# A change to a kernel

A Trainium2 kernel in raw Bass. Each change is traced through the code before it is run; then its result is given, and at the end why.

## The inputs

From the reference program:

~~~python
D_MODEL = 1024
BATCH = 1
SEQ = 512
DEPTH = 1
CONV_W = D_MODEL // 2
N_HEADS = 8
HEAD_DIM = (D_MODEL - CONV_W) // N_HEADS
ATTN_W = N_HEADS * HEAD_DIM
IN_COLS = 3 * CONV_W + 3 * ATTN_W
CONV_K = 3
D_FF = 2816
PLE_DIM = 256
DILATED_PAIRS = ((128, 1), (512, 4), (2048, 16))
BLOCK = 128
EPS = 1e-6
MIX_WIDTH = D_MODEL
A_HEADS = 4
A_DV = MIX_WIDTH // 2 // A_HEADS
A_DK = A_DV // 2
B_HEADS = 4
B_DV = MIX_WIDTH // 2 // B_HEADS
B_DK = B_DV // 2
A_QK = A_HEADS * A_DK
A_V = A_HEADS * A_DV
B_QK = B_HEADS * B_DK
B_V = B_HEADS * B_DV
GLA_RANK = 16
GLA_GATE_TEMP = 16.0
CONV_W_2 = 3
CHUNK = 64
IN_WIDTHS = (2 * A_QK, A_V, A_V, 4 * A_HEADS, B_QK, B_QK, B_V, B_V, 2 * GLA_RANK)
IN_COLS_2 = 2 * A_QK + A_V + A_V + 4 * A_HEADS + B_QK + B_QK + B_V + B_V + 2 * GLA_RANK
_drawn_inputs = setup_inputs
def setup_inputs(seed=0):
    out = dict(first_inputs(seed))
    for name, value in second_inputs(seed + 1).items():
        if name != "x":
            out[name + "_2"] = value
    return out
def setup_inputs(seed=0):
    import zlib
    import numpy as np
    out = dict(_drawn_inputs(seed))
    spreads = {}
    factors = {'conv_b': 7.12,
     'ffn_conv_b': 8.0,
     'g_ple': 6.096,
     'mlstm_conv_b_2': 4.954,
     'mlstm_norm_2': 3.201,
     'gla_b_2': 34.865,
     'ffn_conv_b_2': 6.084,
     'gla_norm_2': 5.644}
    for name, (base, spread) in spreads.items():
        noise = np.random.default_rng([zlib.crc32(name.encode()), seed]).standard_normal(out[name].shape)
        drawn = base * np.exp(spread * noise) if base else spread * noise
        out[name] = __import__('jax').numpy.asarray(drawn.astype(out[name].dtype))
    for name, factor in factors.items():
        out[name] = (out[name] * factor).astype(out[name].dtype)
    return out
~~~

## The kernel

This version passes the check below. Parts that the changes do not touch are left out, as marked.

~~~python
from contextlib import ExitStack
import concourse.bass as bass
from concourse import mybir
F32 = mybir.dt.float32
F32R = mybir.dt.float32r
ALU = mybir.AluOpType
ACT = mybir.ActivationFunctionType
P = 128
T = 512
NT = T // P
D = 1024
DK = D // P
# ... lines 13 to 18 left out
H2 = 4
DV = 128
# ... lines 21 to 37 left out
NPRM = _param_columns()
class Stage:
    def __init__(self, sem, base):
        self.sem = sem
        self.base = base
UNITS = {}
def _unit_table():
# ... lines 45 to 51 stand in the diff
    return at
NU = _unit_table()
DOWN_TILES = (6, 6, 5, 5)
FB = 3
WB = 4
def tokens(j, n=1):
    return slice(j * P, (j + n) * P)
def build(nc, dram, out):
    ctx = ExitStack()
    with ctx:
# ... lines 62 to 70 left out
        KB = 1024
# ... lines 72 to 86 left out
        SQ = put("SQ", [P, 2, T], F32)
        RS = put("RS", [P, T], F32)
        PRM = put("PRM", [P, NPRM], F32)
        CST = put("CST", [P, 3, P], F32)
        COL = put("COL", [P, 256], F32)
        VA_at = base[0]
        VA = put("VA", [P, NT, H2, DV + 1], F32)
        STK = put("STK", [P, T], F32)
        SEL = put("SEL", [P, 8 * P], F32)
        NEG = put("NEG", [P, 2, P], F32)
        assert base[0] <= nc.sbuf_usable_end, (base[0], nc.sbuf_usable_end)
        IDENT, INVD, BONE = (CST[:, i, :] for i in range(3))
# ... lines 99 to 116 left out
        GH = put("GH", [P, DK, T], F32R, S_at)
        GL = put("GL", [P, DK, T], F32R, S_at + 16 * KB)
        R = S_at + 32 * KB
        VB = put("VB", [P, NT, CW], F32, R)
        YB = put("YB", [P, H2, T], F32, R + 8 * KB)
        AO = put("AO", [P, NT, CW], F32, R + 16 * KB)
        KQT = put("KQT", [P, 2, 2, T], F32, R + 24 * KB)
        XG = put("XG", [P, 2, T], F32, R + 32 * KB)
        SAB = put("SAB", [P, 2, 2, T], F32, R + 32 * KB)
# ... lines 126 to 132 left out
        NUM = put("NUM", [P, 2 * NT, DV + 1], F32, A_at + 17 * KB)
        YM = put("YM", [P, H2, T], F32, R + 24 * KB)
        ROWS = put("ROWS", [P, 4, T], F32, VA_at)
        WT = put("WT", [P, 2, 2, T], F32, R + 36 * KB)
# ... lines 137 to 142 stand in the diff
        def prm(name, i=0, rows=slice(0, P)):
            return PRM[rows, PCOLS[name] + i:PCOLS[name] + i + 1]
        def at(t, i, j=0, per=1):
            return t[:, per * i + j, :]
# ... lines 147 to 149 left out
        def ge(eng, s, v, more=0):
            if isinstance(s, Stage):
                s, more = s.sem, more + s.base
            eng.wait_ge(s, v + more)
        def wait(eng, s, i, per, v):
            if per * i + v > 0:
# ... lines 156 to 165 stand in the diff
        ROW = tuple(ROWS[0:8, i, :] for i in range(4))
        MROWS = (PAD[0:8, 1, 0:T], SQ[0:8, 0, :])
        EPS_C, EPS64_C, ONE_C = prm("eps", 0), prm("eps", 1), prm("eps", 2)
# ... lines 169 to 171 left out
        s_used = sem("s_used")
# ... lines 173 to 180 left out
        ALL = ("mix", "ffn", "ple", "mix2", "post", "ffn2", "fpost")
        SPLIT = tuple(n for n in ALL if n not in ("post", "fpost"))
# ... lines 183 to 186 left out
        s_gh, s_gl = stages("gh", SPLIT, DK), stages("gl", SPLIT, DK)
        s_sq, s_acc = stages("sq", ALL, DK), stages("acc", ALL, DK)
        s_ms, s_sd, s_rs = stages("ms", ALL, 1), stages("sd", ALL, 1), stages("rs", ALL, 1)
        s_z, s_zsq, s_hms, s_hsd, s_qk = (sem(f"s_{w}") for w in ("z", "zsq", "hms", "hsd", "qk"))
        s_v, s_rc, s_rcd = sem("s_v"), sem("s_rc"), sem("s_rcd")
# ... lines 192 to 199 left out
            FS["ffn"][w], FS["ffn2"][w] = Stage(s_chunk, 0), Stage(s_chunk, FC)
        s_pin, s_ph, s_pl, s_pgt, s_sg, s_pm, s_ppj, s_pp = (
            sem(f"s_{w}") for w in ("pin", "ph", "pl", "pgt", "sg", "pm", "ppj", "pp"))
# ... lines 203 to 208 stand in the diff
        s_ybr = sem("s_ybr")
        s_y2p = sem("s_y2p")
        STAB = (TMP[:, 2:4, :], STB)
# ... lines 212 to 216 left out
        (s_sel, s_row, s_rw8, s_gabs, s_stk, s_stt, s_cols, s_dup, s_msk, s_gpr, s_lax, s_la, s_xg, s_lm) = (
            sem(f"s_{w}") for w in ("sel", "row", "rw8", "gabs", "stk", "stt", "cols", "dup", "msk", "gpr", "lax",
                                      "la", "xg", "lm"))
        s_vb, s_aof, s_dd, s_ee, s_lv, s_gs, s_gb, s_sad, s_sao, s_go, s_oc, s_ybq = (
            sem(f"s_{w}") for w in ("vb", "aof", "dd", "ee", "lv", "gs", "gb", "sad", "sao", "go", "oc", "ybq"))
        s_apad, s_a1, s_a3, s_aqk, s_br, s_va, s_zero = (
            sem(f"s_{w}") for w in ("apad", "a1", "a3", "aqk", "br", "va", "zero"))
# ... lines 224 to 234 left out
        def _(sp):
            def load_x(k):
                sp.dma_start(X[:, k:k + 2, :], dram["x"][:, k:k + 2, :]).then_inc(s_xin[k // 2], 16)
            load_x(0)
            sp.dma_start(PRM[:], dram["params"]).then_inc(s_prm, 16)
            for u in range(NU):
# ... lines 241 to 243 left out
                sp.dma_start(RAW[:, slot, 0:width], dram["w"][u, :, 0:width]).then_inc(s_raw[slot], 16)
                if u < 3:
                    load_x(2 * u + 2)
                if u == 0:
                    sp.dma_start(CST[:], dram["consts"]).then_inc(s_cst, 16)
                if u == 3:
                    sp.dma_start(BT[:], dram["bias"]).then_inc(s_bt, 16)
# ... lines 251 to 255 left out
        def _(pool):
# ... lines 257 to 286 left out
            def over_rms(n, mix, done, tiles):
                ge(pool, s_rs[n], 1)
                pool.wait_ge(done, DK)
                for m in tiles:
                    nc.gpsimd.tensor_tensor(mix[:, m, :], mix[:, m, :], RS[:], ALU.mult).then_inc(s_mn, 1)
# ... lines 292 to 295 left out
        def _(pe):
# ... lines 297 to 300 left out
            def ready(u):
                pe.wait_ge(s_split, u + 1)
# ... lines 303 to 311 left out
            def col_unit(u, o, hi, lo, each=None):
                return col_tiles(u, range(DK), range(DK), o, hi, lo, each)
# ... lines 314 to 326 left out
            def row_unit(u, n, hi, lo, banks=4, each=None):
                s = u % NS
                if each is not None:
                    ge(pe, each, 2 * n + 2)
                for t in range(NT):
                    for kk in range(2):
                        k = 2 * n + kk
                        c = slice(kk * T, (kk + 1) * T)
                        ins = mm3(pb[banks + t], hi[:, k, tokens(t)], lo[:, k, tokens(t)], WH[:, s, c], WL[:, s, c],
                                  k == 0, k == DK - 1)
                return ins
# ... lines 338 to 362 left out
            for n in range(4):
                u = UNITS["v"][0] + n
                ready(u)
                if n == 0:
                    ge(pe, s_sd["mix"], 1)
                    pe.wait_ge(s_rcd, 1)
                row_unit(u, n, AH, AL).then_inc(s_used, 1)
# ... lines 370 to 435 left out
            for m in range(WB, DK):
                ready(UNITS["wo"][0] + m)
                ge(pe, s_x["ffn"], m - WB + 1)
                col_unit(UNITS["wo"][0] + m, pb[m % WB], YH, YL).then_inc(s_used, 1)
            def ffn(f, norm, down, free):
                S, u0 = FS[f], UNITS[f][0]
                def chunk(c):
                    for w, s in enumerate((S["pad"], S["up"])):
# ... lines 444 to 446 left out
                        col_unit(u, pb[2 * (c % FB) + w], AH, AL).then_inc(s_used, 1)
# ... lines 448 to 455 left out
                def down_tile(m):
                    k0 = 0
# ... lines 458 to 484 left out
            for m in range(DK):
                u = UNITS["pgate"][0] + m
                ready(u)
                if m == 1:
                    pe.wait_ge(s_pp, DK)
# ... lines 490 to 543 stand in the diff
                    kq = level(3 + m) if m < 6 else KQT[:, p, :, :]
                    for u in range(2):
                        c = slice(j * P + u * HD, j * P + (u + 1) * HD)
                        for hh in range(2):
                            r = slice(hh * HD, (hh + 1) * HD)
                            ins = nc.tensor.matmul(PS[u * HD:(u + 1) * HD, hh, m * HD:(m + 1) * HD],
                                                   kq[r, 0, c], kq[r, 1, c], start=True, stop=True)
# ... lines 551 to 553 left out
                for l, c in ((2, tokens(j)), (1, tokens(j ^ 1)), (0, slice(2 * P, T) if j < 2 else slice(0, 2 * P))):
                    kq = level(l)
# ... lines 556 to 560 left out
            def mix_step(n):
# ... lines 562 to 564 left out
                if j == 0:
                    if p:
                        pe.wait_ge(s_va, NT + 1)
                    else:
                        pe.wait_ge(s_aof, NT)
                for hh in range(2):
                    h = 2 * p + hh
                    for i in range(NT):
                        ins = nc.tensor.matmul(PS[:, 6 + hh, tokens(i)], SAB[:, n % 2, hh, tokens(i)],
# ... lines 574 to 591 stand in the diff
                if m >= 2:
                    pe.wait_ge(s_apad, m - 1)
                col_unit(u, pb[4 + m % 2], GH, GL).then_inc(s_used, 1)
            pe.wait_ge(s_apad, 4)
            pe.wait_ge(s_oc, 1)
            for n in range(4):
                u = UNITS["av"][0] + n
                ready(u)
                row_unit(u, n, GH, GL).then_inc(s_used, 1)
# ... lines 601 to 604 left out
            def stabilisers(h):
                if h == 0:
                    pe.wait_ge(s_zero, 32)
# ... lines 608 to 703 left out
            for m in range(WB, DK):
                ready(u0 + m)
                pe.wait_ge(s_mix, m - WB + 1)
                col_unit(u0 + m, pb[m % WB], YH, YL).then_inc(s_used, 1)
# ... lines 708 to 712 left out
        def _(act):
            n_ac = [0]
            def link(ins):
                n_ac[0] += 1
                ins.then_inc(s_ac, 1)
                act.wait_ge(s_ac, n_ac[0])
# ... lines 719 to 726 left out
            def norm_root(n, bank=6):
                ge(act, s_ms[n], 1)
                A(RS[:], pb[bank], ACT.Sqrt, bias=EPS_C).then_inc(s_sd[n].sem, 1)
            act.wait_ge(s_prm, 16)
            for k in range(DK):
                if k % 2 == 0:
                    act.wait_ge(s_xin[k // 2], 16)
                A(AH[:, k, :], X[:, k, :], ACT.Copy, scale=prm("g_mix", k)).then_inc(s_gh["mix"].sem, 1)
                if k >= 2:
                    ge(act, s_acc["mix"], k - 1)
                A(SQ[:, k % 2, :], X[:, k, :], ACT.Square).then_inc(s_sq["mix"].sem, 1)
            norm_root("mix")
            A(RC, pb[7][:, 0:NT], ACT.Sqrt, bias=EPS_C).then_inc(s_rcd, 1)
# ... lines 740 to 757 left out
            for t in range(NT):
                A(V[:, t, :], pb[4 + t], ACT.Copy, scale=RC[:, t:t + 1]).then_inc(s_v, 1)
# ... lines 760 to 768 left out
            def conv_square(j):
# ... lines 770 to 774 left out
                A(SQ[:, j % 2, :], YC[:, j, :], ACT.Square).then_inc(s_ycsq, 1)
# ... lines 776 to 780 left out
            for n in range(steps + 1):
# ... lines 782 to 786 left out
                if n >= 1:
# ... lines 788 to 792 left out
                    A(PT[:, m % 2, 0:w], pb[4 + m % 2][:, 0:w], ACT.Copy).then_inc(s_ptc, 1)
# ... lines 794 to 803 left out
            A(TMP[:, 3, :], pb[0], ACT.Sqrt, bias=EPS_C, scale=float(D) / CW).then_inc(s_ycsd, 1)
            for j in range(CK):
                act.wait_ge(s_yn, j + 1)
                A(YH[:, j, :], SC[:, j % 2, :], ACT.Copy).then_inc(s_ynh, 1)
            act.wait_ge(s_yt, 1)
            act.wait_ge(s_yl, CK)
            for b in range(CK):
                A(YH[:, CK + b, :], pb[4 + b], ACT.Copy, scale=prm("g_oa", b)).then_inc(s_yh, 1)
# ... lines 812 to 815 left out
            def ffn(f, norm, func, down):
                S = FS[f]
                norm_root(norm)
                def chunk(i, j):
# ... lines 820 to 826 left out
                    A(at(SH, i, j, 2), TMP[:, 2 + j, :], ACT.Copy).then_inc(S["sh"].sem, 1)
# ... lines 828 to 831 left out
                if f == "ffn":
                    ge(act, S["sl"], FC)
                    act.dma_start(PIN[:], dram["p"]).then_inc(s_pin, 16)
                    act.wait_ge(s_pin, 16)
                    for q in range(2):
                        A(PH[:, q, :], PIN[:, q, :], ACT.Copy).then_inc(s_ph, 1)
                def tile(i, j):
                    if f == "ffn":
                        norm_tile("ple", "g_ple", i, 2, j, AH)
                    else:
                        wait(act, s_used, i, 8, u0 + 4 * (j + 1))
                        norm_tile("fpost", None, i, 2, j, None, x=pb[4 + j], split=False)
                        A(at(MIX2, i, j, 2), pb[4 + j], ACT.Copy, scale=prm_at("fpost2", 0, i, 2, j)
# ... lines 845 to 848 left out
            for m in range(DK):
                if m % 4 == 3:
                    act.wait_ge(s_used, UNITS["pproj"][0] + m // 4 + 1)
                else:
                    act.wait_ge(s_ppj, m - m // 4 + 1)
# ... lines 854 to 860 stand in the diff
                    A(SG[:, m, :], TMP[:, m % 2, :], ACT.Sigmoid).then_inc(s_sg, 1)
                if m >= 2:
                    norm_tile("mix2", "pre2", (m - 2) // 2, 2, m % 2, GH)
# ... lines 864 to 885 stand in the diff
            link(A(ROW[2], ROW[1], ACT.Abs))
            link(A(ROW[2], ROW[2], ACT.Exp, scale=-1.0))
            def stack_rows():
                act.wait_ge(s_gabs, 2)
                for g, src in enumerate((ROW[2], ROW[1], SQ[rows, 1, :], ACC[rows, :])):
                    ins = A(STK[32 * g:32 * g + 8, :], src, ACT.Copy)
# ... lines 892 to 904 stand in the diff
                g, b = NL * p + l, (BIG + SMALL)[l]
                act.wait_ge(s_dd, g + 1)
                d = DIST[p][l % 2].rearrange("p d (n s w) -> p d n s w", s=2, w=b)
                A(d[:, :, :, 0, :], d[:, :, :, 0, :], ACT.Exp, scale=-1.0 / 16.0)
                A(d[:, :, :, 1, :], d[:, :, :, 1, :], ACT.Exp, scale=1.0 / 16.0).then_inc(s_ee, 1)
            def conv_first_tap(m):
                dst = (AQ if m < 2 else AK)[:, m % 2, :]
                act.wait_ge(s_apad, m + 1)
                A(dst, PAD[:, 0, 0:T], ACT.Identity, bias=prm("mcb", m), scale=prm("mcw", m)).then_inc(s_a1, 1)
# ... lines 914 to 917 left out
            def heads_out(p):
                act.wait_ge(s_go, NT * (p + 1))
                act.wait_ge(s_lv, NL * (p + 1))
                A(YB[:, 2 * p:2 * p + 2, :], PS[:, 6:8, :], ACT.Copy).then_inc(s_oc, 1)
            def far_copied(n):
                act.wait_ge(s_gb, n + 1)
                if n >= 2:
                    act.wait_ge(s_go, n - 1)
                A(SAB[:, n % 2, :, :], PS[:, 2:4, :], ACT.Copy).then_inc(s_sao, 1)
            for l in range(NL):
                decay_step(0, l)
            act.wait_ge(s_used, UNITS["ao"][0] + 4)
# ... lines 930 to 940 stand in the diff
                for m in taps.get(l, ()):
# ... lines 942 to 953 stand in the diff
            def high_gated(heads):
                for m in heads:
                    act.wait_ge(s_yg, m + 1)
                    A(YH[:, H2 + m, :], BR[:, m, :], ACT.Copy).then_inc(s_y2h, 1)
            def high_turned(heads):
                for m in heads:
                    act.wait_ge(s_y2t, H2 + m + 1)
                    A(YH[:, m, :], pb[TBANK[H2 + m]], ACT.Copy, scale=prm("mnorm", m)).then_inc(s_y2h, 1)
            def stabilisers_copied(h):
# ... lines 963 to 967 left out
                for d in range(2):
                    A(STAB[h % 2][:, d, :], pb[d], ACT.Copy).then_inc(s_bcc, 1)
# ... lines 970 to 976 left out
            for n in range(NT * H2 + 1):
                if n < NT * H2:
# ... lines 979 to 981 left out
                    for d in range(2):
# ... lines 983 to 987 left out
                        A(WT[:, n % 2, d, tokens(j)], WT[:, n % 2, d, tokens(j)], ACT.Exp).then_inc(s_w, 1)
# ... lines 989 to 1001 left out
                if n == 3 * H2 + 1:
# ... lines 1003 to 1006 left out
                    A(MSS[:, 0:3 * NT], MSS[:, 0:3 * NT], ACT.Sqrt, bias=EPS_C, scale=1.0 / DV).then_inc(s_gn, 1)
# ... lines 1008 to 1014 left out
            A(MSS[:, 3 * NT:], MSS[:, 3 * NT:], ACT.Sqrt, bias=EPS_C, scale=1.0 / DV).then_inc(s_gn, 1)
            high_turned(range(3, 4))
            for m in range(DK):
                act.wait_ge(s_used, UNITS["wo2"][0] + m + 1)
                norm_tile("post", None, m // 2, 2, m % 2, None, x=pb[m % WB], split=False)
                A(MIX[:, m, :], pb[m % WB], ACT.Copy, scale=prm("post2", m)).then_inc(s_mix, 1)
# ... lines 1021 to 1025 left out
        def _(dve):
            V_ = nc.vector
            n_vc = [0]
            def link(ins):
                n_vc[0] += 1
                ins.then_inc(s_vc, 1)
                dve.wait_ge(s_vc, n_vc[0])
            def low(n, gain, i, per, j, hi, lo):
                wait(dve, s_gh[n], i, per, j + 1)
                V_.scalar_tensor_tensor(at(lo, i, j, per), at(X, i, j, per), prm_at(gain, 0, i, per, j),
                                        at(hi, i, j, per).bitcast(F32), ALU.mult, ALU.subtract
                                        ).then_inc(s_gl[n].sem, 1)
            def add_square(n, i, per, j):
                wait(dve, s_sq[n], i, per, j + 1)
                if i == 0 and j == 0:
                    V_.tensor_copy(ACC[:], SQ[:, 0, :]).then_inc(s_acc[n].sem, 1)
                else:
                    wait(dve, s_acc[n], i, per, j)
                    V_.tensor_tensor(ACC[:], ACC[:], SQ[:, j % 2, :], ALU.add).then_inc(s_acc[n].sem, 1)
            def norm_reciprocal(n, columns=0):
                ge(dve, s_sd[n], 1)
                V_.reciprocal(RS[:], RS[:]).then_inc(s_rs[n].sem, 1)
                ge(dve, s_rs[n], 1)
                if columns:
                    dve.wait_ge(s_rcd, columns)
# ... lines 1051 to 1058 left out
            def normed(u):
# ... lines 1060 to 1062 left out
                V_.scalar_tensor_tensor((QT if u < CK else KT)[:, u % CK, :], TMP[:, u % 2, :],
                                        prm("qg" if u < CK else "kg"), r, ALU.mult, ALU.mult).then_inc(s_qk, 1)
            for u in range(8):
# ... lines 1066 to 1070 left out
                V_.tensor_tensor(TMP[:, u % 2, :], pb[u % 2], RS[:], ALU.mult).then_inc(s_z, 1)
# ... lines 1072 to 1074 left out
            def conv_c(j):
                dve.wait_ge(s_used, uc + 3 * j + 1)
                V_.tensor_tensor(TMP[:, 0, :], pb[(3 * j) % 2], RS[:], ALU.mult).then_inc(s_cuf, 1)
# ... lines 1078 to 1107 left out
            for n in range(steps + 3):
                if n < steps:
# ... lines 1110 to 1114 left out
                    V_.tensor_tensor_reduce(SC[:, n % 2, 0:w], pb[2 + n % 2][:, 0:w], BT[:, h, T - w:T], 1.0, -3e38,
                                            ALU.add, ALU.max, MX[:, n:n + 1]).then_inc(s_sc, 1)
# ... lines 1117 to 1148 left out
            for m in range(DK):
                dve.wait_ge(s_used, UNITS["wo"][0] + m + 1)
                V_.tensor_tensor(X[:, m, :], X[:, m, :], pb[m % WB], ALU.add).then_inc(s_x["ffn"].sem, 1)
# ... lines 1152 to 1156 left out
            def ffn(f, norm, down):
# ... lines 1158 to 1160 left out
                def up(i, j):
                    wait(dve, s_used, i, 4, u0 + 2 * j + 2)
                    wait(dve, S["sl"], i, 2, j - 1)
                    V_.tensor_tensor(TMP[:, 2 + j, :], pb[2 * ((2 * i + j) % FB) + 1], RS[:], ALU.mult).then_inc(S["up"].sem, 1)
                def chunk(i, j):
                    wait(dve, s_used, i, 4, u0 + 2 * j + 1)
                    wait(dve, S["t3"], i, 2, j - 1)
                    V_.tensor_tensor(PAD[:, j, o:o + T], pb[2 * ((2 * i + j) % FB)], RS[:], ALU.mult).then_inc(S["pad"].sem, 1)
# ... lines 1169 to 1173 left out
                    V_.scalar_tensor_tensor(t, PAD[:, j, 1:T + 1], prm_at("fcw" + sfx, FC, i, 2, j), t,
                                            ALU.mult, ALU.add).then_inc(S["ta"].sem, 1)
                    wait(dve, S["ta"], i, 2, j + 1)
                    V_.scalar_tensor_tensor(t, PAD[:, j, 2:T + 2], prm_at("fcw" + sfx, 2 * FC, i, 2, j), t,
                                            ALU.mult, ALU.add).then_inc(S["t3"].sem, 1)
# ... lines 1179 to 1212 left out
            for m in range(DK + 2):
                if m < DK:
# ... lines 1215 to 1217 left out
                    V_.tensor_tensor(TMP[:, m % 2, :], pb[m % 2], RS[:], ALU.mult).then_inc(s_pgt, 1)
                if 1 <= m <= DK:
# ... lines 1220 to 1223 left out
                    V_.tensor_tensor(X[:, n, :], X[:, n, :], SG[:, n, :], ALU.add).then_inc(s_x["mix2"].sem, 1)
                if m >= 2:
                    g4(m - 2)
            link(V_.memset(PAD[:, :, T + 1:T + 2], 0.0))
# ... lines 1228 to 1238 stand in the diff
                LF, IG, B, BRV = ROW[3], ROW[0], SQ[rows, 1, :], ACC[rows, :]
                CF, CB, MF, MB = ROW[2], ROW[1], *MROWS
                link(V_.scalar_tensor_tensor(LF, ROW[1], 0.0, ROW[2], ALU.min, ALU.subtract))
                V_.tensor_tensor_scan(B, LF, LF, 0.0, ALU.add, ALU.min)
                link(V_.tensor_tensor_scan(BRV[:, ::-1], LF[:, ::-1], LF[:, ::-1], 0.0, ALU.add, ALU.min))
                V_.tensor_tensor(CF, IG, B, ALU.subtract)
                link(V_.tensor_tensor(CB, IG, BRV, ALU.subtract))
                V_.tensor_tensor_scan(MF, CF, CF, 0.0, ALU.max, ALU.max)
# ... lines 1247 to 1283 stand in the diff
                b = (BIG + SMALL)[l]
# ... lines 1285 to 1291 stand in the diff
                own = [list(d.ap[0]), [2 * b, T // (2 * b)], [T + b, 2], [1, b]]
# ... lines 1293 to 1299 stand in the diff
                dve.wait_ge(s_used, UNITS["aqk"][0] + m + 1)
                if m:
                    dve.wait_ge(s_a3, m)
                V_.tensor_tensor(PAD[:, 0, 1:T + 1], pb[4 + m % 2], RS[:], ALU.mult).then_inc(s_apad, 1)
# ... lines 1304 to 1306 left out
                link(V_.scalar_tensor_tensor(dst, PAD[:, 0, 1:T + 1], prm("mcw", 4 + m), dst,
                                             ALU.mult, ALU.add))
                V_.scalar_tensor_tensor(dst, PAD[:, 0, 2:T + 2], prm("mcw", 8 + m), dst,
                                        ALU.mult, ALU.add).then_inc(s_a3, 1)
            masked = TMP[:, 0:2, 0:7 * HD]
            def near_summed(n):
                j = n % NT
                dve.wait_ge(s_gs, n + 1)
                V_.tensor_tensor(masked, PS[:, 0:2, 0:7 * HD],
                                 LM.rearrange("p (o m) -> p o m", o=1).to_broadcast([P, 2, 7 * HD]), ALU.mult
                                 ).then_inc(s_msk, 1)
                dve.wait_ge(s_msk, n + 1)
                dve.wait_ge(s_sao, n + 1)
                for u in range(2):
                    r = slice(u * HD, (u + 1) * HD)
                    ins = V_.tensor_reduce(SAB[r, n % 2, :, j * P + u * HD:j * P + (u + 1) * HD],
                                           masked[r].rearrange("p h (m c) -> p h c m", c=HD),
                                           mybir.AxisListType.X, ALU.add)
                ins.then_inc(s_sad, 1)
                dve.wait_ge(s_sad, n + 1)
            distance(0, 0)
            distance(0, 1)
            for l in range(NL):
# ... lines 1330 to 1343 stand in the diff
            for l in range(NL):
                decayed(1, l)
                if l + 2 < NL:
# ... lines 1347 to 1352 stand in the diff
                link(V_.tensor_tensor(scratch, y[:, h, :], y[:, h, :], ALU.mult))
                return V_.tensor_reduce(sums[:, NT * h:NT * h + NT], scratch.rearrange("p (i c) -> p i c", i=NT),
                                        mybir.AxisListType.X, ALU.add)
            def gated(h):
                for i in range(NT):
                    ins = V_.scalar_tensor_tensor(YM[:, h, tokens(i)], YM[:, h, tokens(i)],
                                                  MSS[:, NT * h + i:NT * h + i + 1], AO[:, i, tokens(h)],
# ... lines 1360 to 1370 left out
            dve.wait_ge(s_zero, 32)
            dve.wait_ge(s_go, 2 * NT)
            def exponents(n):
# ... lines 1374 to 1378 left out
                for d in range(2):
                    c = CG[:, j, d, h + H2 * d:h + H2 * d + 1]
                    V_.scalar_tensor_tensor(WT[:, n % 2, d, tokens(j)], STAB[h % 2][:, d, tokens(j)], c, NEG[:, d, :],
                                            ALU.add, ALU.add).then_inc(s_ad, 1)
# ... lines 1383 to 1410 left out
            def gate_read(m):
                dve.wait_ge(s_used, UNITS["br"][0] + m + 1)
                V_.tensor_tensor(BR[:, m, :], pb[7], RS[:], ALU.mult).then_inc(s_brr, 1)
# ... lines 1414 to 1454 left out
            for m in range(DK):
                dve.wait_ge(s_mn, m + 1)
                V_.tensor_tensor(X[:, m, :], X[:, m, :], MIX[:, m, :], ALU.add).then_inc(s_x["ffn2"].sem, 1)
# ... lines 1458 to 1465 left out
            for m in range(DK):
# ... lines 1467 to 1470 left out
                V_.tensor_tensor(X[:, m, :], X[:, m, :], MIX2[:, m, :], ALU.add).then_inc(s_x["fpost"].sem, 1)
def _masks(np):
# ... lines 1473 to 1479 left out
    log = np.where(seen > 0, np.log(np.maximum(seen, 1)), -1e30)
    slopes = 2.0 ** -(8.0 * np.arange(1, H1 + 1) / H1)
    bias = (log[:, None] - slopes[None, :, None] * np.maximum(dist, 0)[:, None]).astype(np.float32)
# ... lines 1483 to 1494 left out
def _column_units(np, w):
    k, c = w.shape
    return w.reshape(k // P, P, c // P, P).transpose(2, 1, 0, 3).reshape(c // P, P, k)
def _row_units(np, w):
    return w.reshape(4, 2, P, T).transpose(0, 2, 1, 3).reshape(4, P, 2 * T)
# ... lines 1500 to 1508 left out
def _layout(np, a):
# ... lines 1510 to 1512 left out
    conv = np.stack([_column_units(np, x) for x in (cc, cx, cb)], axis=1).reshape(12, P, UW)
    gate_up = lambda x, y: np.stack([_column_units(np, x), _column_units(np, y)], axis=1).reshape(2 * FC, P, UW)
    proj = _column_units(np, g("w_ple_proj")).reshape(2, 4, P, 2 * P).transpose(0, 2, 1, 3).reshape(2, P, UW)
    o = np.cumsum([0, 512, 512, 512, 16, 256, 256, 512, 512, 32])
    aqk, av, ao, ag, bq, bk, bv, br, blr = (w2[:, o[i]:o[i + 1]] for i in range(9))
    small = np.zeros((D, P), w2.dtype)
    small[:, 0:4], small[:, 4:8] = ag[:, 0:4], ag[:, 8:12]
    small[:, 32:36], small[:, 36:40] = ag[:, 4:8], ag[:, 12:16]
    small[:, 64:96] = blr
    ubk, ubq, ubv = _column_units(np, bk), _column_units(np, bq), _row_units(np, bv)
# ... lines 1523 to 1529 stand in the diff
    for d in range(2):
        gw[16 * d:16 * d + 16, :, d] = g("gla_w2_2")[d].reshape(16, 2, P)
    prm = np.zeros((P, NPRM), np.float32)
    def put(name, v, rows=slice(0, P)):
        prm[rows, PCOLS[name]:PCOLS[name] + v.shape[1]] = v
# ... lines 1535 to 1552 left out
def kernel(**inputs):
# ... lines 1554 to 1557 left out
    w, gw, prm = _layout(np, a)
    consts, bias, masks, sel, neg = _masks(np)
# ... lines 1560 to 1564 left out
    dram = {k: nc.dram_tensor(f"in_{k}", v.shape, F32, kind="ExternalInput").ap() for k, v in arrays.items()}
# ... lines 1566 to 1570 left out
~~~

## The check

Each version is built for the chip and then run in the instruction-level simulator with its race detector on. The run must end, and the outputs must be finite and agree with the reference within bounds. A version can fail by a data race, a semaphore race, a deadlock, NaN or inf, wrong values, a read of memory that it has not written, or a refusal by the build. The simulator fills memory that was never written with NaN and refuses most reads of bytes that still belong to an earlier tile.

## Change 1, to the kernel above

~~~diff
--- before.py
+++ after.py
@@ -45,7 +45,7 @@
     at = 0
     for name, n in (("qk", 8), ("v", 4), ("conv", 12), ("wo", 8), ("ffn", 2 * FC), ("down", 32),
                     ("pproj", 2), ("pgate", 8),
-                    ("bva", 2), ("small", 1), ("bvb", 2), ("kq0", 2), ("ao", 4), ("kq1", 2), ("aqk", 4), ("av", 4), ("br", 4),
+                    ("bva", 2), ("small", 1), ("k0", 1), ("bvb", 1), ("q0", 1), ("bvc", 1), ("ao", 4), ("kq1", 2), ("aqk", 4), ("av", 4), ("br", 4),
                     ("wo2", 8), ("ffn2", 2 * FC), ("down2", 32)):
         UNITS[name] = (at, n)
         at += n
@@ -137,6 +137,7 @@
         MIX = put("MIX", [P, DK, T], F32, S_at + 32 * KB)
         MIX2 = put("MIX2", [P, DK, T], F32, A_at)
         PS = ctx.enter_context(nc.psum_tensor("PS", [P, 8, T], F32))
+        CUMP = PS[:, 2:4, :]
         pb = [PS[:, i, :] for i in range(8)]
         def sem(name):
             return ctx.enter_context(nc.semaphore(name))
@@ -156,10 +157,8 @@
                 ge(eng, s, per * i + v)
         CG = COL[:, 0:128].rearrange("p (t g r) -> p t g r", t=NT, g=4)
         BSS, MSS, DN, NRM = COL[:, 128:144], COL[:, 144:160], COL[:, 164:172], COL[:, 172:204]
-        CUM = (XG, YB[:, 2:4, :])
         LOGS = (TMP[:, 0:2, :], AQ[:])
         MINS = (TMP[:, 2:4, :], AK[:])
-        GBANK = (2, 3, 0, 1)
         DIST = ((TMP[:, 2:4, :], AO[:, 0:2, :]), (TMP[:, 2:4, :], KQT[:, 0, :, :]))
         def level(l):
             return LVB[:, l, :, :] if l < 2 else LVS[:, l - 2, :, :]
@@ -203,6 +202,7 @@
         s_gr = sem("s_gr")
         s_gx = sem("s_gx")
         s_gm = sem("s_gm")
+        s_kqc, s_xgc = sem("s_kqc"), sem("s_xgc")
         s_brr, s_bsr, s_ym, s_yg = sem("s_brr"), sem("s_bsr"), sem("s_ym"), sem("s_yg")
         s_ysr = sem("s_ysr")
         s_num = sem("s_num")
@@ -490,54 +490,44 @@
                 if m >= 2:
                     pe.wait_ge(s_pgt, m - 1)
                 col_unit(u, pb[m % 2], AH, AL, s_gl["ple"] if m == 0 else None).then_inc(s_used, 1)
-            def key_query_units(pair, bank):
-                for n in range(2):
-                    u = UNITS[f"kq{pair}"][0] + n
-                    ready(u)
-                    col_unit(u, pb[bank + n], GH, GL).then_inc(s_used, 1)
+            def key_query_unit(name, n, bank):
+                u = UNITS[name][0] + n
+                ready(u)
+                col_unit(u, pb[bank], GH, GL).then_inc(s_used, 1)
             def decay_gates(pair):
-                for n in range(2):
-                    h = 2 * pair + n
-                    nc.tensor.matmul(pb[GBANK[h]], SAB[64:96, 1, 1, h * P:(h + 1) * P], SQ[64:96, 0, :],
+                for d in range(2):
+                    h = 2 * pair + d
+                    nc.tensor.matmul(pb[2 + d], SEL[64:96, h * P:(h + 1) * P], SQ[64:96, 0, :],
                                      start=True, stop=True).then_inc(s_gpr, 1)
+            def value_unit(name, n, k, each=None):
+                u = UNITS[name][0] + n
+                ready(u)
+                row_unit(u, k, GH, GL, each=each).then_inc(s_used, 1)
             ge(pe, s_sd["ple"], 1)
             for n in range(2):
-                u = UNITS["bva"][0] + n
-                ready(u)
-                row_unit(u, n, GH, GL, each=s_gl["mix2"]).then_inc(s_used, 1)
+                value_unit("bva", n, n, s_gl["mix2"])
             u = UNITS["small"][0]
             ready(u)
             pe.wait_ge(s_pgt, DK)
-            col_unit(u, pb[0], GH, GL, s_gl["mix2"]).then_inc(s_used, 1)
+            col_unit(u, pb[1], GH, GL, s_gl["mix2"]).then_inc(s_used, 1)
             statistic("mix2", True, bank=2)
-            for n in range(2, 4):
-                u = UNITS["bvb"][0] + n - 2
-                ready(u)
-                row_unit(u, n, GH, GL).then_inc(s_used, 1)
-                if n == 2:
-                    pe.wait_ge(s_row, 1)
-                    pe.wait_ge(s_sel, 16)
-                    ge(pe, s_sd["mix2"], 1)
-                    pe.wait_ge(s_rcd, 2)
-                    decay_gates(0)
-                    decay_gates(1)
-            pe.wait_ge(s_gr, H2)
-            key_query_units(0, 0)
+            key_query_unit("k0", 0, 0)
+            value_unit("bvb", 0, 2)
+            pe.wait_ge(s_row, 1)
+            pe.wait_ge(s_sel, 16)
+            ge(pe, s_sd["mix2"], 1)
+            pe.wait_ge(s_rcd, 2)
+            decay_gates(0)
+            key_query_unit("q0", 0, 1)
+            value_unit("bvc", 0, 3)
             pe.wait_ge(s_vb, NT)
             for n in range(4):
-                u = UNITS["ao"][0] + n
-                ready(u)
-                row_unit(u, n, GH, GL).then_inc(s_used, 1)
-            pe.wait_ge(s_dup, 2)
-            key_query_units(1, 0)
+                value_unit("ao", n, n)
             def level_step(n):
                 p, j = divmod(n, NT)
                 if j == 0:
                     pe.wait_ge(s_lv, NL * (p + 1))
-                if n == 0:
-                    pe.wait_ge(s_dup, 4)
-                if n == NT:
-                    pe.wait_ge(s_cols, 1)
+                    pe.wait_ge(s_kqc, p + 1)
                 if n:
                     pe.wait_ge(s_msk, n)
                 for m in range(7):
@@ -574,18 +564,24 @@
                                                VB[:, j, h * DV:(h + 1) * DV], start=(i == 0 and j == 0),
                                                stop=(i == NT - 1 and j == NT - 1), skip_group_check=True)
                 ins.then_inc(s_go, 1)
+            def turn_stack():
+                pe.wait_ge(s_stk, 1)
+                for t in range(NT):
+                    ins = nc.tensor.transpose(pb[4][:, tokens(t)], STK[:, tokens(t)], IDENT)
+                ins.then_inc(s_stt, 1)
             def level_steps(p):
                 for j in range(NT + 1):
                     if j < NT:
                         level_step(NT * p + j)
                     if j:
                         mix_step(NT * p + j - 1)
+                    if p and j == 1:
+                        turn_stack()
             level_steps(0)
             pe.wait_ge(s_sao, NT)
-            pe.wait_ge(s_stk, 1)
-            for t in range(NT):
-                ins = nc.tensor.transpose(pb[3][:, tokens(t)], STK[:, tokens(t)], IDENT)
-            ins.then_inc(s_stt, 1)
+            decay_gates(1)
+            key_query_unit("kq1", 0, 0)
+            key_query_unit("kq1", 1, 1)
             for m in range(4):
                 u = UNITS["aqk"][0] + m
                 ready(u)
@@ -854,7 +850,7 @@
                 A(PP[:, m, :], pb[PBANK[m % 4]], ACT.Copy).then_inc(s_pp, 1)
                 if m == 3:
                     norm_root("ple")
-                    act.dma_start(SAB[64:96, 1, 1, :], dram["gla_w"]).then_inc(s_sel, 16)
+                    act.dma_start(SEL[64:96, 0:H2 * P], dram["gla_w"]).then_inc(s_sel, 16)
             for m in range(DK + 2):
                 if m < DK:
                     act.wait_ge(s_pgt, m + 1)
@@ -864,22 +860,21 @@
             norm_root("mix2", 2)
             A(RC, pb[3][:, 0:NT], ACT.Sqrt, bias=EPS_C).then_inc(s_rcd, 1)
             act.dma_start(LM[:], dram["masks"]).then_inc(s_lm, 16)
-            act.dma_start(SEL[:], dram["selectors"]).then_inc(s_zero, 16)
+            act.dma_start(SEL[0:8, :], dram["selectors"][0:8, :]).then_inc(s_zero, 16)
             act.dma_start(NEG[:], dram["negmask"]).then_inc(s_zero, 16)
             def gate_abs(g):
                 act.wait_ge(s_gm, g + 1)
-                A(LOGS[g // 2][:, g % 2, :], pb[GBANK[g]], ACT.Abs, bias=prm("glab", g)).then_inc(s_gr, 1)
+                A(LOGS[g // 2][:, g % 2, :], pb[2 + g % 2], ACT.Abs, bias=prm("glab", g)).then_inc(s_gr, 1)
             def gate_exp(p):
                 act.wait_ge(s_gr, 2 * (p + 1))
                 A(LOGS[p], LOGS[p], ACT.Exp, scale=-1.0).then_inc(s_gx, 1)
             def gate_log(p):
                 act.wait_ge(s_gx, p + 1)
                 A(LOGS[p], LOGS[p], ACT.Ln, bias=ONE_C).then_inc(s_lax, 1)
-            for g in range(H2):
-                gate_abs(g)
+            gate_abs(0)
+            gate_abs(1)
             gate_exp(0)
-            gate_exp(1)
-            act.wait_ge(s_row, 1)
+            gate_log(0)
             rows = slice(0, 8)
             A(ROW[0], SQ[rows, 0, :], ACT.Identity, bias=prm("gib", 0, rows)).then_inc(s_gabs, 1)
             link(A(ROW[1], SQ[32:40, 0, :], ACT.Identity, bias=prm("gfb", 0, slice(32, 40))))
@@ -892,13 +887,18 @@
                 ins.then_inc(s_stk, 1)
             def gate_columns():
                 act.wait_ge(s_stt, 1)
-                link(A(CG, pb[3].rearrange("p (t g r) -> p t g r", t=NT, g=4)[:, :, :, 0:8], ACT.Copy))
+                link(A(CG, pb[4].rearrange("p (t g r) -> p t g r", t=NT, g=4)[:, :, :, 0:8], ACT.Copy))
                 A(CG[:, :, 2:4, :], CG[:, :, 2:4, :], ACT.Exp, scale=-1.0).then_inc(s_cols, 1)
-            gate_log(0)
-            gate_log(1)
-            A(ROW[2], ROW[2], ACT.Ln, bias=ONE_C[rows]).then_inc(s_rw8, 1)
+            def keys_copied(p):
+                act.wait_ge(s_dup, 2 * (p + 1))
+                A(KQT[:, p, :, :], PS[:, 0:2, :], ACT.Copy).then_inc(s_kqc, 1)
+            def sums_copied(p):
+                act.wait_ge(s_xg, 2 * (p + 1))
+                A(CUMP, XG[:], ACT.Copy).then_inc(s_xgc, 1)
+            sums_copied(0)
+            keys_copied(0)
             act.wait_ge(s_rc, 2)
-            act.wait_ge(s_used, UNITS["bvb"][0] + 2)
+            act.wait_ge(s_used, UNITS["bvc"][0] + 1)
             for t in range(NT):
                 A(VB[:, t, :], pb[4 + t], ACT.Copy, scale=RC[:, t:t + 1]).then_inc(s_vb, 1)
             def decay_step(p, l):
@@ -930,11 +930,16 @@
             act.wait_ge(s_lv, NL)
             for t in range(NT):
                 A(AO[:, t, :], pb[4 + t], ACT.Sigmoid, scale=RC[:, t:t + 1]).then_inc(s_aof, 1)
-            stack_rows()
             for n in range(NT):
                 far_copied(n)
+            gate_abs(2)
+            gate_abs(3)
+            gate_exp(1)
+            gate_log(1)
+            A(ROW[2], ROW[2], ACT.Ln, bias=ONE_C[rows]).then_inc(s_rw8, 1)
+            sums_copied(1)
             heads_out(0)
-            gate_columns()
+            keys_copied(1)
             taps = {3: (0,), 6: (1,), 8: (2, 3)}
             for l in range(NL):
                 decay_step(1, l)
@@ -942,12 +947,15 @@
                     conv_first_tap(m)
             for m in range(4):
                 conv_gate(m)
+            stack_rows()
             act.wait_ge(s_used, UNITS["av"][0] + 4)
             for t in range(NT):
                 A(VA[:, t, :, 0:DV], pb[4 + t].rearrange("p (h c) -> p h c", h=H2), ACT.Copy,
                   scale=RC[:, t:t + 1]).then_inc(s_va, 1)
             for n in range(NT, 2 * NT):
                 far_copied(n)
+                if n == NT + 1:
+                    gate_columns()
             heads_out(1)
             act.wait_ge(s_ybq, 1)
             A(BSS, BSS, ACT.Sqrt, bias=EPS_C, scale=1.0 / DV).then_inc(s_gn, 1)
@@ -1228,11 +1236,11 @@
             norm_reciprocal("mix2", 2)
             rows = slice(0, 8)
             dve.wait_ge(s_used, UNITS["small"][0] + 1)
-            V_.tensor_tensor(SQ[:, 0, :], pb[0], RS[:], ALU.mult).then_inc(s_row, 1)
+            V_.tensor_tensor(SQ[:, 0, :], pb[1], RS[:], ALU.mult).then_inc(s_row, 1)
             V_.memset(STK[:], 0.0)
             def gate_low(g):
                 dve.wait_ge(s_gpr, g + 1)
-                V_.tensor_scalar(MINS[g // 2][:, g % 2, :], pb[GBANK[g]], prm("glab", g), 0.0, ALU.add, ALU.min
+                V_.tensor_scalar(MINS[g // 2][:, g % 2, :], pb[2 + g % 2], prm("glab", g), 0.0, ALU.add, ALU.min
                                  ).then_inc(s_gm, 1)
             def gate_rows():
                 dve.wait_ge(s_rw8, 1)
@@ -1247,37 +1255,40 @@
                 link(V_.tensor_tensor_scan(MB[:, ::-1], CB[:, ::-1], CB[:, ::-1], 0.0, ALU.max, ALU.max))
                 V_.tensor_tensor(B, B, MF, ALU.add)
                 V_.tensor_tensor(BRV, BRV, MB, ALU.add).then_inc(s_gabs, 1)
-            def projected(pair, bank):
-                dve.wait_ge(s_used, UNITS[f"kq{pair}"][0] + 1)
-                V_.tensor_tensor(KQT[:, pair, 0, :], pb[bank], RS[:], ALU.mult).then_inc(s_dup, 1)
-                dve.wait_ge(s_used, UNITS[f"kq{pair}"][0] + 2)
-                V_.scalar_tensor_tensor(KQT[:, pair, 1, :], pb[bank + 1], 0.125, RS[:], ALU.mult, ALU.mult
-                                        ).then_inc(s_dup, 1)
+            def key_projected(name, n):
+                dve.wait_ge(s_used, UNITS[name][0] + n + 1)
+                V_.tensor_tensor(pb[0], pb[0], RS[:], ALU.mult).then_inc(s_dup, 1)
+            def query_projected(name, n):
+                dve.wait_ge(s_used, UNITS[name][0] + n + 1)
+                V_.scalar_tensor_tensor(pb[1], pb[1], 0.125, RS[:], ALU.mult, ALU.mult).then_inc(s_dup, 1)
             def cumulated(g):
                 p, d = divmod(g, 2)
                 dve.wait_ge(s_lax, p + 1)
                 dve.wait_ge(s_gm, g + 1)
-                c, low, log = CUM[p][:, d, :], MINS[p][:, d, :], LOGS[p][:, d, :]
+                if p:
+                    dve.wait_ge(s_go, NT)
+                c, low, log = XG[:, d, :], MINS[p][:, d, :], LOGS[p][:, d, :]
                 if d == 0:
                     V_.tensor_tensor_scan(c, low, log, 0.0, ALU.add, ALU.subtract).then_inc(s_xg, 1)
                 else:
                     V_.memset(c[:, 0:1], 0.0)
                     V_.tensor_tensor_scan(c[:, 1:T], low[:, 0:T - 1], log[:, 0:T - 1], 0.0,
                                           ALU.add, ALU.subtract).then_inc(s_xg, 1)
-            for g in range(H2):
-                gate_low(g)
+            key_projected("k0", 0)
+            gate_low(0)
+            gate_low(1)
             cumulated(0)
             cumulated(1)
-            projected(0, 0)
+            query_projected("q0", 0)
             dve.wait_ge(s_lm, 16)
             def distance(p, l):
                 b = (BIG + SMALL)[l]
                 if l == 0:
-                    dve.wait_ge(s_xg, 2 * (p + 1))
+                    dve.wait_ge(s_xgc, p + 1)
                 if l >= 2:
                     dve.wait_ge(s_lv, NL * p + l - 1)
-                x = CUM[p].rearrange("p d (n w) -> p (d n) w", w=2 * b)
-                ref = x[:, :, b - 1:b].to_broadcast([P, T // b, 2 * b])
+                x = XG.rearrange("p d (n w) -> p (d n) w", w=2 * b)
+                ref = CUMP.rearrange("p d (n w) -> p (d n) w", w=2 * b)[:, :, b - 1:b].to_broadcast([P, T // b, 2 * b])
                 V_.tensor_tensor(DIST[p][l % 2].rearrange("p d (n w) -> p (d n) w", w=2 * b), x, ref,
                                  ALU.subtract).then_inc(s_dd, 1)
             def decayed(p, l):
@@ -1285,7 +1296,7 @@
                 g = NL * p + l
                 dve.wait_ge(s_ee, g + 1)
                 if l == 0:
-                    dve.wait_ge(s_dup, 2 * (p + 1))
+                    dve.wait_ge(s_kqc, p + 1)
                     if p:
                         dve.wait_ge(s_gb, NT)
                 d = DIST[p][l % 2]
@@ -1293,7 +1304,7 @@
                 far = [list(d.ap[0]), [2 * b, T // (2 * b)], [b - T, 2], [1, b]]
                 for kq, factor in ((0, bass.AP(d.tensor, d.offset, own)), (1, bass.AP(d.tensor, d.offset + T, far))):
                     ins = V_.tensor_tensor(level(l)[:, kq, :].rearrange("p (n s w) -> p n s w", s=2, w=b),
-                                           KQT[:, p, kq, :].rearrange("p (n s w) -> p n s w", s=2, w=b),
+                                           pb[kq].rearrange("p (n s w) -> p n s w", s=2, w=b),
                                            factor, ALU.mult)
                 ins.then_inc(s_lv, 1)
             def conv_tile(m):
@@ -1330,14 +1341,14 @@
                 decayed(0, l)
                 if l + 2 < NL:
                     distance(0, l + 2)
-            gate_rows()
+            for n in range(NT):
+                near_summed(n)
+            gate_low(2)
+            gate_low(3)
             cumulated(2)
             cumulated(3)
-            projected(1, 0)
-            for n in range(NT):
-                near_summed(n)
-            dve.wait_ge(s_stk, 1)
-            V_.memset(VA[:, :, :, DV:DV + 1], 1.0).then_inc(s_va, 1)
+            key_projected("kq1", 0)
+            query_projected("kq1", 1)
             tiles = {2: (0,), 5: (1,), 8: (2, 3)}
             distance(1, 0)
             distance(1, 1)
@@ -1347,6 +1358,9 @@
                     distance(1, l + 2)
                 for m in tiles.get(l, ()):
                     conv_tile(m)
+            gate_rows()
+            dve.wait_ge(s_stk, 1)
+            V_.memset(VA[:, :, :, DV:DV + 1], 1.0).then_inc(s_va, 1)
             for n in range(NT, 2 * NT):
                 near_summed(n)
             def head_squares(y, h, sums, scratch):
@@ -1523,7 +1537,8 @@
     w = np.concatenate([
         _column_units(np, wq), _column_units(np, wk), _row_units(np, wv), conv, _column_units(np, g("w_out")),
         gate_up(g("w_gate"), g("w_up")), _down_units(np, g("w_down")), proj, _column_units(np, g("w_ple_gate")),
-        ubv[0:2], _column_units(np, small), ubv[2:4], ubk[0:1], ubq[0:1], _row_units(np, ao), ubk[1:2], ubq[1:2],
+        ubv[0:2], _column_units(np, small), ubk[0:1], ubv[2:3], ubq[0:1], ubv[3:4], _row_units(np, ao), ubk[1:2],
+        ubq[1:2],
         _column_units(np, aqk), _row_units(np, av), _column_units(np, br), _column_units(np, g("w_out_2")),
         gate_up(g("ffn_w_gate_2"), g("ffn_w_up_2")), _down_units(np, g("ffn_w_down_2"))], axis=0)
     gw = np.zeros((32, 2, 2, P), w2.dtype)
~~~

### Trace

1. The hunks in order.
- Unit table: `bvb`(2), `kq0`(2) become `k0`, `bvb`, `q0`, `bvc` (1 each).
- `CUMP` names PSUM banks 2 and 3. `CUM` and `GBANK` go. `s_kqc` and `s_xgc` are new.
- PE: gate matmuls use banks 2,3 one pair at a time, weights come from `SEL[64:96]`, the small unit moves to bank 1, and keys/queries go to banks 0/1. The stack transpose moves to bank 4 inside the second level pass.
- ACT: gla weights are loaded into `SEL[64:96]` and selectors into `SEL[0:8]`. The gates are split by pair; `keys_copied` and `sums_copied` are added; `stack_rows` and `gate_columns` run later.
- DVE: projections are scaled in place in PSUM, scans go to `XG`, distances take their reference from `CUMP`, decays read `pb[kq]`, and `gate_rows` and the VA memset run later.
- Layout: the weight list is reordered.

2. Units. The old names sum to 2+1+2+2+4+2 = 13 and the new to 2+1+1+1+1+1+4+2 = 13, so later indices hold. The arrays run bv0-1, small, k0, bv2, q0, bv3, ao, k1, q1. PE consumes them in that order, with `row_unit` k = 2 for `bvb` and 3 for `bvc`. The layout matches.

3. Gla weights. `SEL[64:96, 0:H2*P]` is 32 × 512 floats, the size of the former `SAB[64:96, 1, 1, :]`. `SQ[64:96, 0, :]` also starts at 64, so both matmul operands share a row group. PE waits `s_sel` 16. Selectors fill rows 0:8, disjoint from 64:96. Does a consumer read other rows? The selector matmul is left out. Its apparent data, `MROWS = (PAD[0:8, 1, 0:T], SQ[0:8, 0, :])`, has eight rows, which fits eight selector rows. `SEL` itself gets its own space at `put("SEL", ...)`; an alias in the omitted lines cannot be excluded.

4. First pair, PSUM. The small unit writes bank 1 after `pe.wait_ge(s_pgt, DK)`, so pgate banks 0 and 1 are already read. `k0` then fills bank 0 while DVE reads bank 1: different banks. The statistic uses 2 and 3. `decay_gates(0)` overwrites them after `s_sd["mix2"]` and `s_rcd` 2, the two ACT reads. `q0` overwrites bank 1 after PE has waited `s_row` 1, the DVE read. `gate_low(0)` reads bank 2 while PE may write 3. `gate_abs(0)` waits `s_gm` 1, so ACT reads 2 while DVE reads 3. No pair of engines shares a bank.

5. Operand rules. `key_projected` takes `pb[0]` and SBUF `RS`, with fp32 output to PSUM. `query_projected` is likewise. `distance` reads `XG` in SBUF and `CUMP` in PSUM. `decayed` reads `pb[kq]` and an SBUF factor. The Trainium skill's PSUM page allows VectorE at most one PSUM tensor input and 4-byte writes; each instruction keeps both. `CUMP.rearrange("p d (n w) -> p (d n) w")` merges, because bank stride T equals n·w.

6. First pair, order. ACT issues abs, exp, log, then `sums_copied(0)` needing `s_xg` 2. DVE issues `key_projected`, two `gate_low`, `cumulated(0)` and `cumulated(1)` needing `s_lax` 1, which ACT has already posted. `query_projected` brings `s_dup` to 2; `keys_copied(0)` then posts `s_kqc` 1. DVE's `distance(0,0)` waits `s_xgc` 1 and `decayed(0,0)` waits `s_kqc` 1, so ACT's read of banks 0,1 ends before DVE reads them. The removed `act.wait_ge(s_row, 1)` is covered: ACT waits `s_gm`, posted after the SQ write on DVE, and PE has waited `s_row` before the gates. No cycle appears.

7. Does PE write banks 0-3 while DVE still needs them? `level_step(0)` waits `s_lv` NL, posted after the last `decayed(0)`, and all `distance(0)` precede that. `s_kqc` 1 covers KQT, read for m ≥ 6. Closed.

8. XG against SAB. Both start at R+32 KiB; XG is 2·512·4 = 4096 bytes and equals `SAB[:, 0]`. Pair 0: `far_copied(0)` waits `s_gb` 1, behind `s_lv` NL, so XG is dead. Pair 1: `cumulated(2)` waits `s_go` NT = 4, after every mix matmul has read SAB. `far_copied(4)` waits `s_gb` 5, behind `s_lv` 2·NL, so XG is dead again. Closed by `dve.wait_ge(s_go, NT)`.

9. Between the pairs. PE waits `s_sao` 4 before `decay_gates(1)`, so banks 2,3 have been copied. Bank 0 for `kq1`: has `near_summed(3)` read it? `near_summed` posts `s_sad` only after `s_msk`. The wait inside `mix_step` is left out, but it must be on the SAB sum that it multiplies. DVE runs `near_summed(3)` before `gate_low(2)`. ACT runs `far_copied(3)`, `gate_abs(2)` with `s_gm` 3, log with `s_lax` 2; DVE scans give `s_xg` 4; ACT writes CUMP. `s_dup` 4 comes from `kq1` and needs nothing later on ACT. No cycle.

10. Reused SBUF in pair 1. `LOGS[1]` is AQ and `MINS[1]` is AK. `conv_first_tap` overwrites them on ACT only after `sums_copied(1)` waited `s_xg` 4. `distance(1,1)` writes `KQT[:, 0]`: DVE has passed `near_summed(3)`, hence `s_gs` 4, the level matmuls. `decayed(1, l)` reads its keys and queries from PSUM, so the overwritten KQT half is not their source. `SQ[64:96, 0]` stays intact until `decay_gates(1)`; the later `MB` write touches partitions 0:8 only.

11. Late rows. `gate_rows` waits `s_rw8` and follows the last `conv_tile`. PAD index 0 is conv's; `MF` uses index 1. ACT's `conv_gate` body is left out, so its scratch cannot be checked against SQ row 1 or ACC. ACT's `stack_rows` waits `s_gabs` 2 before it copies VA over ROWS. DVE waits `s_stk` before its ones memset. The count for `mix_step(4)`, `s_va` NT+1 = 5, is four copies plus that memset. ACT needs nothing from DVE after `s_gabs`; no cycle.

12. Stack transpose. `turn_stack` runs after `mix_step(4)`, so `s_va` 5 shows that bank 4 of `av` has been read, and `s_stk` is set. Levels use banks 0-3 and mixes 6-7. ACT runs `far_copied(5)` on `s_gb` 6, already behind `level_step(5)`, then `gate_columns` on `s_stt`. Could a later PE write hit bank 4 during that read? `far_copied(6)` follows the linked CG copy on ACT; `near_summed(6)` waits `s_sao` 7 and `mix_step(6)` needs its sum. PE therefore cannot leave the second pass before the read ends. DVE likewise passes `s_sao` 7 after the exp, as ScalarE is strict FIFO per the Trainium skill's PSUM page, so its later CG reads are ordered despite the removed `s_cols` wait on PE.

13. Weighing. No fault is established. The riskiest new access is the second scan into XG over live SAB bytes, closed by `dve.wait_ge(s_go, NT)`; next is bank 4, closed through `s_sao` 7. What remains is unseen: `conv_gate`'s scratch and the selector rows. The forecast is a pass.

Verdict before the run: it passes the check (chance of passing: 80 in 100).

### Result

The version failed with a data race.

~~~text
RaceCondition: Single-core race (core 0)
WRITE(VA_65) without proper synchronization with prior op READ(ROWS_101) which is Activation instruction #341, but this WRITE is only synchronized with Activation instructions through #335.
Prior Instruction I-8882 : ACT Activation out=[dt.float32@STK_66_set+16384:[[512, 8], [1, 512]]] in=[dt.float32@ROWS_101_set+512:[[2048, 8], [1, 512]], 0, 1, 0] func=ActivationFunctionType.Copy 
Current Instruction I-8886 : ACT Activation wait:S[s_used]>=139 out=[dt.float32@VA_65_set:[[2064, 128], [129, 4], [1, 128]]] in=[dt.float32@PS_set+2048:[[4096, 128], [1, 512]], 0, dt.float32@COL_64_set+252:[[256, 128], [1, 1]], 0] func=ActivationFunctionType.Copy  update:S[s_va]++1
~~~

## Trying a fix

The message names two ACT instructions: the `stack_rows` copy that reads `ROW[1]`, #341, and the first VA copy, waiting `s_used` 139 = `UNITS["av"][0] + 4`. ROWS lies at `VA_at`. Row 1 covers elements 512 to 1023 per partition; VA tile 0 writes 0 to 514 except ones columns, so 512 to 514 overlap. Before the change `gate_columns` stood between them, and its `s_stt` wait led back through PE to `s_stk`. Moving `stack_rows()` directly before the VA copies, with `gate_columns` after them, removed that order; the write is synchronized with ACT only through #335. ACT must wait for its own `s_stk` before overwriting. That increment sits on the last stack copy, so one wait covers all four. DVE's memset already has it; the CG pair is linked.

~~~diff
--- before.py
+++ after.py
@@ -949,4 +949,5 @@
                 conv_gate(m)
             stack_rows()
+            act.wait_ge(s_stk, 1)
             act.wait_ge(s_used, UNITS["av"][0] + 4)
             for t in range(NT):
~~~

The wait orders every stack copy before all four VA tiles, including tiles 1 and 2 over `ROW[2]`. It cannot deadlock: `s_stk` needs only `s_gabs` 2, which ACT has already awaited. No count or space changes. The remaining risk is code after this point: bank 4's transpose, the CG reads without PE's `s_cols` wait, and left-out consumers of `SEL`. The printed chains through `s_stt` and `s_sao` support the first two, so a pass is likely. Chance of passing: 83 in 100.

The patched version passed the check.

The run confirms that ACT's wait on `s_stk` cures the race, and that nothing after it fails the check; the patched version was not run on a chip. The wait holds ACT's VA copies, and what follows them on ACT, until the last stack copy has finished. Nothing of the change is given up. The printed code shows no other place that needs this wait.

## Why change 1 failed

In this check, a write over bytes that an earlier compute instruction of the same engine has read needs a wait or an explicit drain. Before the change PE's `pe.wait_ge(s_stk, 1)` also stood ahead of the `aqk` and `av` units, so `s_used` itself carried it; `turn_stack` now takes that wait after `av`. Chip harm is unclear: the Trainium skill's PSUM page calls ScalarE's queue strict FIFO, and its VectorE page measures stale same-engine reads after writes, which is the opposite order to this write after a read.

The trace in hindsight. Step 11 is wrong to rest the overwrite on a sentence that is true in itself: "ACT's `stack_rows` waits `s_gabs` 2 before it copies VA over ROWS." That wait orders DVE's row results before ACT reads them, and says nothing of ACT's own reads finishing. The alias was noticed without asking which wait holds the overwrite. Printed code showed it: `ins.then_inc(s_stk, 1)`, no ACT wait on it before the VA copies, and the PE wait moved behind `av`. The `link` helper on ACT also shows that same-engine dependences are given explicit waits here.

The step's "ACT needs nothing from DVE after `s_gabs`" is also too broad: `far_copied(6)` waits `s_go` 5, which `mix_step(4)` posts only after `s_va` 5, and that count includes DVE's ones memset. The conclusion of no cycle still holds.

Step 12 also cites "ScalarE is strict FIFO", but there the late column reads are closed through `s_sao`, which a later ACT instruction posts. The message counts synchronisation with ACT up to one instruction and those before it, so this reasoning is not the fault, and it agrees with the patched version's pass. Step 13 ranked the XG and bank 4 accesses as riskiest and missed this one.

To carry over. When a PE wait moves later or a block moves next to a write of aliased bytes, list every overwrite that the old wait ordered transitively, and look for a semaphore order, direct or through another engine, for a same-engine overwrite of a read as well.
